# A change to a kernel

A Trainium2 kernel in Tile. Each change is traced through the code before it is run; then its result is given, and at the end why.

## The inputs

From the reference program:

~~~python
D_MODEL = 1024
BATCH = 1
SEQ = 256
DEPTH = 2
RET_HEADS = 4
RET_HEAD_DIM = 64
RET_WIDTH = RET_HEADS * RET_HEAD_DIM
RET_CHUNK = 128
SSM_GROUP_CH = 16
SSM_GROUPS = 16
SSM_WIDTH = SSM_GROUPS * SSM_GROUP_CH
SSM_STATE = 64
MLA_HEADS = 4
MLA_NOPE = 128
MLA_ROPE = 64
MLA_V = 128
MLA_QK = MLA_NOPE + MLA_ROPE
MLA_WIDTH = MLA_HEADS * MLA_V
MLA_Q_RANK = 256
MLA_KV_RANK = 128
ATTN_BLOCK = 128
D_MIX = RET_WIDTH + SSM_WIDTH + MLA_WIDTH
ROPE_DIM = 64
ROPE_BASE = 10000.0
D_FF = 3584
N_EXPERTS = 8
TOP_K = 2
MOE_BLOCK = 128
N_DENSE = (DEPTH + 1) // 2
N_MOE = DEPTH // 2
EPS = 1e-6
NEG_INF = -1e30
IN_SPLITS = (RET_WIDTH, RET_WIDTH, RET_WIDTH, RET_WIDTH, SSM_WIDTH, MLA_Q_RANK, MLA_KV_RANK, MLA_ROPE)
IN_COLS = sum(IN_SPLITS)
kernel_name = 'hybrid_retnet_s5_mla_moe_block'
~~~

The reference program's inputs, by name, type and shape:

~~~text
x: float32 [1, 256, 1024]
c: float32 [1, 1024]
positions: int32 [1, 256]
ada_w: float32 [2, 1024, 6144]
ada_b: float32 [2, 6144]
norm_pre_mix: float32 [2, 1024]
norm_post_mix: float32 [2, 1024]
norm_pre_ffn: float32 [2, 1024]
norm_post_ffn: float32 [2, 1024]
w_in: float32 [2, 1024, 1728]
ret_norm: float32 [2, 256]
ssm_a_re: float32 [2, 16, 64]
ssm_a_im: float32 [2, 16, 64]
ssm_b_re: float32 [2, 16, 64, 16]
ssm_b_im: float32 [2, 16, 64, 16]
ssm_c_re: float32 [2, 16, 16, 64]
ssm_c_im: float32 [2, 16, 16, 64]
ssm_d: float32 [2, 16, 16]
ssm_log_dt: float32 [2, 16]
ssm_glu_w: float32 [2, 256, 256]
ssm_glu_b: float32 [2, 256]
ssm_norm: float32 [2, 256]
mla_q_norm: float32 [2, 256]
mla_w_uq: float32 [2, 256, 768]
mla_kv_norm: float32 [2, 128]
mla_w_ukv: float32 [2, 128, 1024]
mla_norm: float32 [2, 512]
w_out: float32 [2, 1024, 1024]
ffn_w_gate: float32 [1, 1024, 3584]
ffn_w_up: float32 [1, 1024, 3584]
ffn_w_down: float32 [1, 3584, 1024]
moe_router: float32 [1, 1024, 8]
moe_w_gate: float32 [1, 8, 1024, 3584]
moe_w_up: float32 [1, 8, 1024, 3584]
moe_w_down: float32 [1, 8, 3584, 1024]
~~~

## The kernel

This version passes the check below. Parts that the changes do not touch are left out, as marked.

~~~python
import math
from contextlib import ExitStack
import numpy as np
import concourse.bass as bass
import concourse.tile as tile
from concourse import mybir
import concourse._compat as _compat
def _quiet(msg, *args, **kwargs):
    pass
_compat.warn_once_per_call_stack = _quiet
_compat.log.warn_once_per_call_stack = _quiet
F32 = mybir.dt.float32
F32R = mybir.dt.float32r
I32 = mybir.dt.int32
U32 = mybir.dt.uint32
AF = mybir.ActivationFunctionType
OP = mybir.AluOpType
AX = mybir.AxisListType
L = 2
D = 1024
DFF = 3584
NE = 8
EPS = 1e-6
IN_COLS = 1728
TWO_PI = 2.0 * math.pi
MAGIC = 1.5 * 2.0 ** 23
E32 = float(np.float32(math.e))
E_REST = math.log(math.e / E32)
def _parts_of_two_pi():
    out, rest = [], TWO_PI
    for _ in range(3):
        e = math.floor(math.log2(rest))
        q = 2.0 ** (e - 8)
        c = math.floor(rest / q) * q
        out.append(c)
        rest -= c
    out.append(float(np.float32(rest)))
    return out
PI_PARTS = _parts_of_two_pi()
C_ID, C_ONE, C_I32, C_E4, C_INV, C_MID, C_LT, C_IOTA, C_E8, C_MIX, C_CAUS, C_DEC = (
    0, 128, 256, 288, 292, 324, 324, 452, 580, 588, 588, 716)
C_END = C_DEC + 4 * 256
def shape_constants():
# ... lines 44 to 47 left out
    k[:, C_I32:C_I32 + 32] = np.tile(np.eye(32), (4, 1))
# ... lines 49 to 61 left out
PC_PRE_MIX, PC_PRE_FFN, PC_RET, PC_SSM, PC_QN, PC_KVN, PC_MLN, PC_GLB, PC_SSD, PC_ARE, PC_AIM, PC_LDT, PC_C, PC_N = (
    0, 16, 32, 36, 40, 44, 46, 54, 58, 62, 78, 94, 110, 118)
WIN = (('u', 1024, 256, 0, 8), ('m0', 1280, 448, 0, 4), ('m1', 1280, 448, 4, 8), ('q0', 0, 512, 0, 4),
       ('q1', 0, 512, 4, 8), ('v0', 512, 512, 0, 4), ('v1', 512, 512, 4, 8))
def lay_out(i):
    o = {'positions': i['positions'], 'k_const': shape_constants()}
    cols = lambda v: v.reshape(-1, 128).T
    pc = np.zeros((128, PC_N), np.float32)
    for off, v in ((PC_PRE_MIX, i['norm_pre_mix']), (PC_PRE_FFN, i['norm_pre_ffn']), (PC_RET, i['ret_norm']),
                   (PC_SSM, i['ssm_norm']), (PC_QN, i['mla_q_norm']), (PC_KVN, i['mla_kv_norm']),
# ... lines 72 to 74 left out
        v = cols(v)
        pc[:, off:off + v.shape[1]] = v
    o['k_par'] = pc
    s5 = np.zeros((L, 2, 64, 4, 8, 2, 16), np.float32)
    for j, v in enumerate((i['ssm_b_re'], i['ssm_b_im'])):
# ... lines 80 to 103 left out
    return {n: np.ascontiguousarray(v) for n, v in o.items()}
ORDER0 = ('xxBZxRZBBxMOxxZxxxNxONPxxxSPZZZZZZxxxMZZxxxxZxZxxxxxBZBBBBxOSSBZBxZMPxPxPZZZxMZZZxZZPZxZBx'
          'xxNxxxxSxPRMxxPxxxxOBBxSxPZRZSZSxPPMxZBxxBSxRZxPxONSxxBxxPBxxMxMxxxBSSOPBZMxPSxBxBxSxZxxBM'
          'RxSxxPMxRMBSxxxxRxMxBxOZxMxxMxxxxZBMSxBxRBSSMBOMBMMBBMxxMMBPORxS')
ORDER1 = ('PRxPRRBBxBBPBPPxxxOxSxxxxPxxPPxSPSRxBxxSxxOBxxBxPBRMBxxSPxxBBxxxSxORRPxMxxBBxxSSMxSMSMMORP'
          'BxPMMMSMBMBRBSMOBMMBxxBBxxBxxMOMPPRBPOOSxxx')
CST_PAD, ADP_PAD = 104, 48
class Null:
    def __getattr__(self, name):
        return self
    def __call__(self, *args, **kwargs):
        return self
    def __getitem__(self, key):
        return self
    def __iter__(self):
        return iter(())
    def __enter__(self):
        return self
    def __exit__(self, *args):
        return False
class Stream:
    def __init__(self, K, order=None):
        self.K, self.order, self.dry = K, order or [], order is None
        self.next, self.tiles, self.used = 0, {}, [0, 0, 0, 0]
    def pump(self):
        K = self.K
        while self.next < len(self.order):
            key, src, shapes, phase = self.order[self.next]
            if callable(src):
                if not K.places:
                    return
                src = src(K.places)
            free = [n > u for n, u in zip((K.NS, K.NSY, K.NSX if phase == K.phase else 0), self.used)]
            if True in free:
                where = free.index(True)
                t = (K.stg, K.stgy, K.stgx)[where].tile([128, 2048], F32, name="st")
            elif K.once:
                where, t = 3, K.once.pop()
            else:
                return
            self.used[where] += 1
            w = sum(k * n for k, n in shapes)
            K.nc.sync.dma_start(t[:, :w], src)
            views, o = [], 0
            for k, n in shapes:
                views.append(t[:, o:o + k * n].rearrange("p (k n) -> p k n", n=n))
                o += k * n
            self.tiles[key] = (views, where)
            self.next += 1
    def get(self, key, src, *shapes):
        if self.dry:
            self.order.append((key, src, shapes, self.K.phase))
            return [self.K.null] * len(shapes)
        self.pump()
        return self.tiles[key][0]
    def loaded(self, key):
        self.pump()
        return key in self.tiles
    def done(self, key):
        if self.dry:
            return
        self.used[self.tiles.pop(key)[1]] -= 1
        self.pump()
class Halves:
    def __init__(self, halves):
        self.halves = halves
    def __getitem__(self, i):
        n = self.halves[0].shape[1]
        return self.halves[i[1] // n][(i[0], i[1] % n) + i[2:]]
class Kernel:
    NS = 5
    NSX = NSY = 0
    stgx = stgy = once = None
    NH = 5
    NC = DFF // 512
    KINDS = 'sbbbbsss'
    TURNS = (0, 1, 2, 5, 3, 6, 4, 7)
    places = None
    def __init__(self, tc, a, dbg=None, order=None):
        self.a, self.dbg = a, dbg or {}
        self.null = Null()
        self.tc = tc if order is not None else self.null
        nc = self.nc = self.tc.nc
        self.T, self.V, self.S, self.G = nc.tensor, nc.vector, nc.scalar, nc.gpsimd
# ... lines 188 to 190 left out
        self.porder, self.wanted = [], set()
        if order is not None:
            order, self.porder = order
        self.stream = Stream(self, order)
    def dump(self, name, ap):
        if name in self.dbg:
            self.nc.sync.dma_start(self.a['dbg_' + name], ap)
    def bank(self, tag):
        return self.psum.tile([128, 512], F32, name=tag, bufs={'a': 4, 'b': 3, 'd': 1}[tag])
    def bg(self, n=1):
        for _ in range(n):
            if self.queue:
                self.queue.pop(0)()
    def split_half(self, raw, j, E=None):
        _, k, n = raw.shape
        k //= 2
        hi, lo = (self.spl.tile([128, 1024], F32R, name=name)[:, :k * n].rearrange("p (k n) -> p k n", n=n)
                  for name in ("wh", "wl"))
        src = raw[:, j * k:(j + 1) * k]
        self.S.copy(hi, src)
        (E or self.V).tensor_sub(lo, src, hi.bitcast(F32))
        return hi, lo
    def ahead(self, n=1, E=None):
        if self.stream.dry:
            return
        while n and self.pnext < 2 * len(self.porder):
            if self.plive >= self.NH or not self.stream.loaded(self.porder[self.pnext // 2]):
                return
            self.emit_split(E)
            n -= 1
    def emit_split(self, E=None):
        i, j = divmod(self.pnext, 2)
        key = self.porder[i]
        self.parts.setdefault(key, []).append(self.split_half(self.stream.tiles[key][0][0], j, E))
        self.plive += 1
        self.pnext += 1
        if j:
            self.stream.done(key)
    def want(self, key, src, k, n):
        if self.stream.dry and key not in self.wanted:
            self.wanted.add(key)
            self.stream.get(key, src, (k, n))
            self.porder.append(key)
    def w_piece(self, key, src, k, n):
        if self.stream.dry:
            self.want(key, src, k, n)
            return self.null, self.null
        self.stream.pump()
        while len(self.parts.get(key, ())) < 2:
            self.emit_split()
        return tuple(Halves(v) for v in zip(*self.parts[key]))
    def w_done(self, key, ahead=9):
        if self.stream.dry:
            return
        self.plive -= len(self.parts.pop(key))
        if ahead:
            self.ahead(ahead)
    def w_half(self, key, ahead=9):
        if self.stream.dry:
            return
        self.parts[key].pop(0)
        self.plive -= 1
        if ahead:
            self.ahead(ahead)
    def rpow(self, out, src, scale, n):
        self.V.tensor_scalar(out, src, scale, EPS, op0=OP.mult, op1=OP.add)
        self.G.tensor_tensor(out, out, self.mhalf[:, :n], op=OP.pow)
    def rsq2(self, ss):
        self.V.scalar_tensor_tensor(ss[:, 0:1], ss[:, 0:1], EPS, ss[:, 1:2], op0=OP.add, op1=OP.add)
        self.G.tensor_tensor(ss[:, 0:1], ss[:, 0:1], self.mhalf[:, :1], op=OP.pow)
    def wkt(self, shape, name, dt=F32, bufs=None):
        b = 4
        for n in shape[1:]:
            b *= n
        if b > 8192:
            raise ValueError(name)
        for lim, tag in ((4096, "h8"), (2048, "f4"), (1024, "f2"), (512, "f1")):
            if b > lim:
                t = self.wk.tile([128, 2 * lim // 4], dt, name=name, tag=tag, bufs=self.SLOTS[tag])
                return self.shaped(t, shape)
        return self.wk.tile(shape, dt, name=name, bufs=bufs or 1)
    def shaped(self, t, shape):
        w = 1
        for n in shape[1:]:
            w *= n
        v = t[:shape[0], :w]
        if len(shape) == 3:
            v = v.rearrange("p (a b) -> p a b", a=shape[1])
        elif len(shape) == 4:
            v = v.rearrange("p (a b c) -> p a b c", a=shape[1], b=shape[2])
        elif len(shape) == 5:
            v = v.rearrange("p (a b c d) -> p a b c d", a=shape[1], b=shape[2], c=shape[3])
        return v
    def setup(self):
        nc, a, cst = self.nc, self.a, self.cst
        cst.tile([128, CST_PAD], F32, name="cpad")
        self.adp.tile([128, ADP_PAD], F32, name="apad")
        kc = self.kc = cst.tile([128, C_MIX], F32, name="kc")
        self.km = self.adp.tile([128, C_END - C_MIX], F32, name="km")
        pc = self.pc = cst.tile([128, PC_N], F32, name="pc")
        nc.sync.dma_start(pc, a['k_par'])
        nc.sync.dma_start(kc[:, :C_MID], a['k_const'][:, :C_MID])
        pos = self.pos = self.adp.tile([128, 2], I32, name="pos")
        nc.scalar.dma_start(pos, a['positions'].rearrange("o (t p) -> p (o t)", p=128))
        self.load_layer(0, nc.scalar)
        self.x = cst.tile([128, 2, D], F32, name="x")
        self.rs = [cst.tile([128, 2], F32, name=f"rs{t}") for t in range(2)]
        self.dg = [self.adp.tile([128, 128], F32, name=f"dg{t}") for t in range(2)]
        nc.scalar.dma_start(self.x, a['x'])
        self.router = self.adp.tile([128, 8, 8], F32, name="router")
        self.ident = kc[:, C_ID:C_ID + 128]
        self.ones = kc[:, C_ONE:C_ONE + 128]
        self.mhalf = cst.tile([128, 8], F32, name="mhalf")
        self.G.memset(self.mhalf, -0.5)
        self.ebase = cst.tile([128, 8], F32, name="ebase")
        self.G.memset(self.ebase, E32)
        cs = cst.tile([128, 8], F32, name="cs")
        self.S.activation(cs, pc[:, PC_C:PC_C + 8], AF.Silu)
        self.c32 = self.adp.tile([128, 8, 32], F32, name="c32")
        self.V.tensor_copy(self.c32, cs[:, :, None].to_broadcast([128, 8, 32]))
        self.ldt = pc[:, PC_LDT:PC_LDT + 16]
    def setup_late(self):
        nc, a = self.nc, self.a
        nc.scalar.dma_start(self.kc[:, C_MID:], a['k_const'][:, C_MID:C_MIX])
        nc.scalar.dma_start(self.km, a['k_const'][:, C_MIX:])
        nc.scalar.dma_start(self.router.rearrange("p k e -> p (k e)"), a['router'])
    def rope_tables(self):
        cst, kc, pos = self.cst, self.kc, self.pos
        posf = self.adp.tile([128, 2], F32, name="posf")
# ... lines 320 to 325 left out
        self.cos2 = self.adp.tile([128, 2, 2, 32], F32, name="cos2")
        self.sin2 = self.adp.tile([128, 2, 2, 32], F32, name="sin2")
# ... lines 328 to 333 left out
    def sincos(self, x, n, sn, cs):
        V = self.V
# ... lines 336 to 348 left out
    def pexp(self, out, x, tmp, n):
        self.G.tensor_tensor(out, self.ebase[:, :n], x, op=OP.pow)
        self.V.tensor_scalar(tmp, x, E_REST, 1.0, op0=OP.mult, op1=OP.add)
        self.V.tensor_mul(out, out, tmp)
    def load_layer(self, l, q):
        t = self.P[l] = self.s5p.tile([128, 4, 8, 32], F32, name="s5par")
        q.dma_start(t.rearrange("p a g h -> p (a g h)"), self.a['k_s5'][l])
    def load_bias(self, l, u):
        t = self.b4[l, u] = self.adp.tile([128, 512], F32, name="b4", bufs=2)
        self.nc.gpsimd.dma_start(t, self.a['ada_b'][l, u][:, None, :].to_broadcast([4, 32, 512]))
    def ada_steps(self, l, u):
        state = {}
        gs = slice(64 * (u - 1), 64 * u)
        def piece(k):
            def f():
                if k == 0:
                    state['p'] = self.bank("d")
                    if u == 0:
                        self.m4 = self.adp.tile([128, 512], F32, name="m4")
# ... lines 368 to 375 left out
                for g in range(4):
                    self.T.matmul(state['p'][32 * g:32 * g + 32, :], self.c32[:, k, :],
                                  st[:, 0, g * 512:(g + 1) * 512], start=(k == 0), stop=(k == 7),
                                  skip_group_check=True)
                self.stream.done(key)
            return f
        def total():
            r = state['r'] = self.b4.pop((l, u))
            self.V.tensor_add(r, state['p'], r)
            if u:
                self.V.tensor_mul(r[gs], r[gs], self.m4[gs])
        def fin():
# ... lines 388 to 393 left out
            def rowb(g0, name):
                t = (self.adp if name == 'Gm' else self.cst).tile([128, 1024], F32, name=name)
                d = self.dram.tile([2, 512], F32, name="rowd")
                self.nc.gpsimd.dma_start(d, r[32 * g0:32 * g0 + 64:32, :])
                self.nc.gpsimd.dma_start(t, d.rearrange("a (o n) -> o (a n)", o=1).to_broadcast([128, 1024]))
                return t
            def put(key, g0, gain):
                t = self.cst.tile([128, 8], F32, name=key, bufs=2)
                tv, src = t.rearrange("p (g i) -> p g i", g=2), pcs[:, g0:g0 + 2]
                if gain is None:
                    self.V.tensor_copy(tv, src)
                else:
                    gn = self.pc[:, gain + 8 * l:gain + 8 * l + 8].rearrange("p (g i) -> p g i", g=2)
                    self.V.scalar_tensor_tensor(tv, src, 1.0, gn, op0=OP.add, op1=OP.mult)
                self.mod[l, key] = t
            if u == 0:
                put('Bm', 0, None)
                put('Am', 2, PC_PRE_MIX)
            elif u == 1:
                self.mod[l, 'Gm'] = rowb(0, "Gm")
                put('Bf', 2, None)
            else:
                put('Af', 0, PC_PRE_FFN)
                self.mod[l, 'Gf'] = rowb(2, "Gf")
                if l == L - 1:
                    self.fold_router(l)
        return [piece(i) for i in range(8)] + [total, fin]
    def s5_prep(self, l, E, E2, E3):
        V, T, S, P = self.V, self.T, self.S, self.P[l]
        tl = lambda shape, name: self.s5p.tile(shape, F32, name=name)
        par = self.pc[:, PC_ARE:PC_ARE + 32].rearrange("p (c l g) -> p l c g", c=2, l=2)[:, l]
        n8 = lambda name, n=1: tl([128, n, 8], "s5" + name)
        bc = lambda v, n: v[:, None].to_broadcast([128, n] + list(v.shape[1:]))
        dt, pr, r, tmp = n8("dt"), n8("pr", 2), n8("r"), n8("tmp")
        self.pexp(dt[:, 0], self.ldt[:, 8 * l:8 * l + 8], tmp[:, 0], 8)
        V.tensor_mul(pr, par, dt.to_broadcast([128, 2, 8]))
        self.pexp(r[:, 0], pr[:, 0], tmp[:, 0], 8)
        yield
        Q = tl([128, 5, 3, 2, 8], "Q")
        LP = Q[:, :, 1:3, 0]
        V.memset(Q[:, 4], 0.0)
        V.memset(Q[:, 4, 1], 1.0)
        pw = lambda k: Q[:, 4 - k]
        self.sincos(pr[:, 1], 8, pw(1)[:, 2, 1], pw(1)[:, 1, 1])
        V.tensor_mul(pw(1)[:, 1:3, 0], pw(1)[:, 1:3, 1], r.to_broadcast([128, 2, 8]))
        V.tensor_scalar(pw(1)[:, 0], pw(1)[:, 2], -1.0, None, op0=OP.mult)
        def cmul(o, x, y, q):
            V.tensor_mul(q[0], bc(x[:, 1], 2), y[:, 1:3])
            V.tensor_mul(q[1], bc(x[:, 2], 2), y[:, 0:2])
            V.tensor_add(o[:, 1:3], q[0], q[1])
            V.tensor_scalar(o[:, 0], o[:, 2], -1.0, None, op0=OP.mult)
# ... lines 445 to 473 left out
        BB = tl([128, 2, 8, 128], "BB")
        sq4 = lambda: (tl([128, 4, 4, 32], "q1"), tl([128, 4, 4, 32], "q2"))
        for c in range(2):
            for g4 in range(2):
                gs = slice(4 * g4, 4 * g4 + 4)
                pre = self.s5p.tile([128, 4, 4, 32], F32, name="pre", tag="s5x")
# ... lines 480 to 490 left out
        CZ = tl([128, 2, 5, 8, 32], "CZ")
# ... lines 492 to 507 left out
        TT = tl([128, 2, 4, 32], "TT")
# ... lines 509 to 521 left out
        W = tl([128, 2, 8, 64], "W")
# ... lines 523 to 542 left out
        R4 = self.s5p.tile([128, 8, 64], F32, name="R4", tag="s5x")
# ... lines 544 to 546 left out
    def norm(self, t, diag=True):
        ss = self.rs[t]
        sq = [self.wkt([128, 512], "nsq") for _ in range(2)]
        for h in range(2):
            self.S.activation(sq[h], self.x[:, t, h * 512:(h + 1) * 512], AF.Square, scale=D ** -0.5,
                              accum_out=ss[:, h:h + 1])
        self.rsq2(ss)
        if diag:
            self.V.tensor_scalar(self.dg[t], self.ident, ss[:, 0:1], None, op0=OP.mult)
    def turn_x(self, t, k4):
        p = self.bank("a")
        for k in range(4):
            kk = 4 * k4 + k
            self.T.matmul(p[:, k * 128:(k + 1) * 128], self.x[:, t, kk * 128:(kk + 1) * 128], self.dg[t],
                          start=True, stop=True)
        return p
    def gain_x(self, p, k4, A, B):
        hf = self.wkt([128, 4, 128], "hf")
        for k in range(4):
            kk = 4 * k4 + k
            src, a, b = p[:, k * 128:(k + 1) * 128], A[:, kk:kk + 1], B[:, kk:kk + 1]
            if k4:
                self.V.tensor_scalar(hf[:, k], src, a, b, op0=OP.mult, op1=OP.add)
            else:
                self.S.activation(hf[:, k], src, AF.Identity, bias=b, scale=a)
        return hf
    def parts_of_h(self):
        return self.wkt([128, 8, 256], "hh", F32R), self.wkt([128, 8, 256], "hl", F32R)
    def turn_h(self, t, A, B):
        ps = [self.turn_x(t, k4) for k4 in range(2)]
        return [self.gain_x(ps[k4], k4, A, B) for k4 in range(2)]
    def split_h(self, t, hf, parts):
        hh, hl = parts
        ts = slice(t * 128, (t + 1) * 128)
        for k4 in range(2):
            ks = slice(4 * k4, 4 * k4 + 4)
            self.S.copy(hh[:, ks, ts], hf[k4])
            self.V.tensor_sub(hl[:, ks, ts], hf[k4], hh[:, ks, ts].bitcast(F32))
    def enter(self, parts, A, B):
        self.end_post()
        hf = self.turn_h(0, A, B)
        yield
        self.end_norm()
        self.split_h(0, hf, parts)
        yield
        self.split_h(1, self.turn_h(1, A, B), parts)
    def end_post(self):
        if self.tail:
            self.drain(self.post(1, *self.tail))
    def end_norm(self, diag=True):
        if self.tail:
            self.norm(1, diag)
        self.tail = None
    def mm3(self, out, xh, xl, wh, wl, start, stop):
        self.T.matmul(out, xh, wh, start=start, stop=False, skip_group_check=True)
        self.T.matmul(out, xh, wl, start=False, stop=False, skip_group_check=True)
        self.T.matmul(out, xl, wh, start=False, stop=stop, skip_group_check=True)
    def rope(self, out, src, t, nh, tmp):
        V = self.V
        c = self.cos2[:, t][:, None].to_broadcast([128, nh, 2, 32])
        s = self.sin2[:, t][:, None]
        V.tensor_mul(out, src, c)
        for h in range(2):
            V.tensor_mul(tmp[:, :, h], src[:, :, 1 - h], s[:, :, h].to_broadcast([128, nh, 32]))
        V.tensor_add(out, out, tmp)
    def post(self, t, ys, gate, room=None):
        V, S = self.V, self.S
        ss = self.wkt([128, 2], f"pss{t}")
        hs = [slice(h * 512, (h + 1) * 512) for h in range(2)]
        temp = lambda i, name, h: room[i][:, hs[h]] if room else self.wkt([128, 512], name)
        yg = []
        for h in range(2):
            S.activation(temp(0, "psq", h), ys[h], AF.Square, scale=D ** -0.5, accum_out=ss[:, h:h + 1])
        for h in range(2):
            yg.append(temp(1, "pyg", h))
            V.tensor_mul(yg[h], ys[h], gate[:, hs[h]])
            if h == 0:
                self.rsq2(ss)
        for h in range(2):
            xs = self.x[:, t, hs[h]]
            V.scalar_tensor_tensor(xs, yg[h], ss[:, 0:1], xs, op0=OP.mult, op1=OP.add)
            yield
    def cat_parts(self, k0, srcs, gains, t=None):
        ts = slice(0, 256) if t is None else slice(t * 128, (t + 1) * 128)
        for k, (src, gain) in enumerate(zip(srcs, gains), k0):
            self.S.activation(self.ch[:, k, ts], src, AF.Copy, scale=gain)
        for k, (src, gain) in enumerate(zip(srcs, gains), k0):
            self.V.scalar_tensor_tensor(self.cl[:, k, ts], src, gain, self.ch[:, k, ts].bitcast(F32),
                                        op0=OP.mult, op1=OP.subtract)
    def mixer(self, l, order, chains):
        self.m = {}
        if l:
            self.want(('win', l, 'u'), self.a['win_u'][l], 8, 256)
        g = dict(P=self.ch_proj(l), S=self.ch_s5(l), M=self.ch_mla(l), R=self.ch_ret(l), O=self.ch_out(l),
                 B=self.ch_bg(), x=self.ch_ahead())
        g.update(chains)
        for c in order:
            next(g[c], None)
        left = list(chains) + list('PSMRBO')
        while left:
            left = [c for c in left if next(g[c], self) is not self]
    def ch_start(self):
        for t in range(2):
            self.norm(t)
            yield
        self.rope_tables()
        yield
        self.setup_late()
    def ch_bg(self):
        while len(self.queue) > self.keep:
            self.bg()
            yield
    def ch_ahead(self):
        while True:
            self.ahead(2)
            yield
    def proj_piece(self, l, i, ps):
        hh, hl = self.m['h']
        name, _, width, k0, k1 = WIN[i]
        key = ('win', l, name)
        wh, wl = self.w_piece(key, self.a['win_' + name][l], k1 - k0, width)
        for t in range(2):
            for k in range(k0, k1):
                s = slice(t * 128, (t + 1) * 128)
                self.mm3(ps[t][:, :width], hh[:, k, s], hl[:, k, s], wh[:, k % 4], wl[:, k % 4], k == 0, k == 7)
        self.w_done(key, 0)
    def ch_proj(self, l):
        V, S, T, G, wkt, m = self.V, self.S, self.T, self.G, self.wkt, self.m
# ... lines 675 to 739 left out
        V, S, T, wkt, m = self.V, self.S, self.T, self.wkt, self.m
# ... lines 741 to 773 left out
        st = wkt([128, 2, 8, 64], "st5")
# ... lines 775 to 842 left out
    def trade(self):
        self.c_s5.close()
        self.stgy = self.c_all.enter_context(self.tc.tile_pool(name="stgy", bufs=4, side="right"))
        self.NSY = 4
    def get_ukv(self, l):
        m = self.m
        if 'ukv' not in m:
            ukv, glu = self.stream.get(('ukv', l), self.a['ukv'][l], (1, 1024), (2, 256))
            m['ukv'], m['ukv_uses'] = (ukv[:, 0], glu), 2
        return m['ukv']
    def ukv_done(self, l):
        self.m['ukv_uses'] -= 1
        if not self.m['ukv_uses']:
            self.stream.done(('ukv', l))
    def ch_mla(self, l):
        V, S, T, wkt, m, kc = self.V, self.S, self.T, self.wkt, self.m, self.kc
# ... lines 859 to 993 left out
        V, S, T, wkt, m, kc = self.V, self.S, self.T, self.wkt, self.m, self.kc
# ... lines 995 to 1058 left out
        def part(k4, h, w, t):
            wh, wl = w
            s = slice(t * 128, (t + 1) * 128)
            for k in range(4 * k4, 4 * k4 + 4):
                self.mm3(ps[t][h], self.ch[:, k, s], self.cl[:, k, s], wh[:, k % 4], wl[:, k % 4],
                         k == 0, k == 7)
        def get(k4, h):
            return self.w_piece(('wout', l, k4, h), self.a['w_out'][l, k4, h], 4, 512)
# ... lines 1067 to 1086 left out
    def ffn_args(self, name, c, i, e=0):
        src = self.a[name]
        if e:
            at = lambda places: src[bass.ds(places[e], 1), c, i].rearrange("o p w -> (o p) w")
        else:
            at = src[0, c, i]
        return (('ffn', name, e, c, i), at, 4, 512)
    def raw_piece(self, name, c, i, e):
        key, src, k, n = self.ffn_args(name, c, i, e)
        return key, self.stream.get(key, src, (k, n))[0]
    def ffn_piece(self, name, c, i, e=0):
        p = self.ffn_args(name, c, i, e)
        return (p[0],) + tuple(self.w_piece(*p))
    def ffn_dense(self, l, side=None):
        V, S, T = self.V, self.S, self.T
# ... lines 1102 to 1108 left out
        ys = []
        NC = self.NC
        hT = {}
        def adv(n):
            for _ in range(n):
                if side is not None:
                    next(side, None)
# ... lines 1116 to 1132 left out
        def down_part(c, i, w, t, f):
            th, tlo = hT[c]
            s = slice(t * 128, (t + 1) * 128)
            self.mm3(ys[t][i], th[:, f, s], tlo[:, f, s], w[0][:, f], w[1][:, f], c == 0 and f == 0,
                     c == NC - 1 and f == 3)
        def down(c):
            for i in range(2):
                key, wh, wl = self.ffn_piece('fd', c, i)
                for f in range(4):
                    for t in range(2):
                        down_part(c, i, (wh, wl), t, f)
                    if f == 1:
                        self.w_half(key)
                self.w_done(key)
            hT.pop(c)
# ... lines 1148 to 1186 left out
    def fold_router(self, l):
        A, B = self.mod[l, 'Af'], self.mod[l, 'Bf']
        self.rw = self.cst.tile([128, 8, 8], F32, name="rw")
        self.rb = self.cst.tile([128, 8], F32, name="rb")
        t = self.wkt([128, 8, 8], "rbt")
        s = self.wkt([128, 8], "rbs")
        for o, m in ((self.rw, A), (t, B)):
            self.V.tensor_mul(o, self.router, m[:, :, None].to_broadcast([128, 8, 8]))
        self.V.tensor_reduce(s, t.rearrange("p k e -> p e k"), axis=AX.X, op=OP.add)
        p = self.bank("d")
        self.T.matmul(p[:, :8], self.ones, s, start=True, stop=True)
        self.V.tensor_copy(self.rb, p[:, :8])
    def route(self, A, B):
        V, S, T, G, kc, wkt = self.V, self.S, self.T, self.G, self.kc, self.wkt
        self.xnh = wkt([128, 2, D], "xnh", F32R)
        self.xnl = wkt([128, 2, D], "xnl", F32R)
        self.acc = wkt([128, 2, D], "acc")
        pl = self.bank("b")
        lg = wkt([128, 2, 8], "lg")
        def turned(t):
            hf = []
            for k4 in range(2):
# ... lines 1209 to 1213 left out
                v = p.rearrange("p (k t) -> p k t", k=4)
                if t and k4:
                    V.tensor_copy(hf[1], v)
                else:
                    S.copy(hf[k4], v)
            return hf
        def logits(t, hf):
            for kk in range(8):
                T.matmul(pl[:, t * 8:(t + 1) * 8], hf[kk // 4][:, kk % 4], self.rw[:, kk],
                         start=(kk == 0), stop=(kk == 7))
        def scaled(t):
            V.scalar_tensor_tensor(lg[:, t], pl[:, t * 8:(t + 1) * 8], self.rs[t][:, 0:1], self.rb,
                                   op0=OP.mult, op1=OP.add)
        def parts(t):
            r = self.rs[t][:, 0:1]
            S.activation(self.xnh[:, t], self.x[:, t], AF.Copy, scale=r)
            V.scalar_tensor_tensor(self.xnl[:, t], self.x[:, t], r, self.xnh[:, t].bitcast(F32),
                                   op0=OP.mult, op1=OP.subtract)
# ... lines 1232 to 1234 left out
        hf.append(turned(1))
        self.end_norm(False)
        self.ahead(1)
        parts(1)
# ... lines 1239 to 1254 left out
        M = wkt([128, 2, 8], "rM", F32R)
# ... lines 1256 to 1261 left out
        T.matmul(p[:, 0:8], lt, M[:, 0], start=True, stop=True)
        T.matmul(p[:, 8:16], ones, M[:, 0], start=True, stop=False)
        T.matmul(p[:, 8:16], lt, M[:, 1], start=False, stop=True)
        E = wkt([128, 6, 8], "rE")
        pm, wt, cnt = E[:, 2:4], E[:, 4:6], E[:, 1]
# ... lines 1267 to 1269 left out
        R = self.R = wkt([128, 7, 9], "rR")
# ... lines 1271 to 1273 left out
        p = self.bank("b")
        T.matmul(p[:, :8], ones, M[:, 0], start=True, stop=False)
        T.matmul(p[:, :8], ones, M[:, 1], start=False, stop=True)
        V.tensor_copy(cnt, p[:, :8])
        d = wkt([128, 2], "rd")
# ... lines 1279 to 1295 left out
        P = wkt([128, 8, 8], "rP")
# ... lines 1297 to 1300 left out
        RR = wkt([128, 6, 8, 8], "rRR")
# ... lines 1302 to 1305 left out
        for i, slots in ((0, 64.0), (1, 128.0), (5, 64.0), (8, 192.0)):
# ... lines 1307 to 1309 left out
    def know_places(self):
        if not self.stream.dry:
            sp = [mybir.EngineType.SP]
            self.places = [0] + [self.nc.values_load(self.ri[0:1, i:i + 1], engines=sp, min_val=0, max_val=NE - 1)
                                 for i in range(1, NE)]
            self.stream.pump()
    def onehots(self, at, n, w):
        g = self.wkt([128, 2, 256], "gm", F32R)
        iota = self.kc[:, C_IOTA:C_IOTA + w]
        for t in range(2):
            self.V.tensor_tensor(g[:, t, :n * w].rearrange("p (j s) -> p j s", j=n),
                                 iota[:, None].to_broadcast([128, n, w]),
                                 at[:, t, :, None].to_broadcast([128, n, w]), op=OP.is_equal)
        return g
    def gather(self, g, w, A, B, X, ahead=0):
        V, S, T = self.V, self.S, self.T
        hf = {}
        def first(d2):
            h = hf[d2] = X[0][:, 2 * d2:2 * d2 + 2] if len(X) == 1 else self.wkt([128, 2, 256], "hf")
            ps = [self.bank("a"), self.bank("a")]
            for dd in range(2):
# ... lines 1331 to 1341 left out
        def second(d2):
            h = hf.pop(d2)[:, :, :w]
            if len(X) == 2:
                hi, lo = (x[:, 2 * d2:2 * d2 + 2, :w] for x in X)
                S.copy(hi, h)
                V.tensor_sub(lo, h, hi.bitcast(F32))
# ... lines 1348 to 1355 left out
    def slot_side(self, g, j, w0, w1):
        T, S = self.T, self.S
        gs = [g[:, t, j * 128:(j + 1) * 128].bitcast(F32) for t in range(2)]
        p = self.bank("a")
        for t in range(2):
            T.transpose(p[:, t * 128:(t + 1) * 128], gs[t], self.ident)
        T.matmul(p[:, 256:257], gs[0], w0, start=True, stop=False)
        T.matmul(p[:, 256:257], gs[1], w1, start=False, stop=True)
        gt = self.wkt([128, 256], "gt", F32R)
        ws = self.wkt([128, 1], "ws", bufs=3)
        S.copy(gt, p[:, :256])
        S.copy(ws, p[:, 256:257])
        return gt, ws
    def half_up(self, p, X, wh, wl, i, half):
        for k in range(4):
            xh, xl = (x[:, 4 * i + k] for x in X)
            self.mm3(p, xh, xl, wh[:, k], wl[:, k], i == 0 and k == 0,
                     i == 1 and k == 3)
            if k == 1:
                half()
    def raw_up(self, p, x, w, i):
        for k in range(4):
            for t in range(2):
                self.T.matmul(p[64 * t:64 * t + 64, :256], x[:, 4 * i + k], w[:, k, 256 * t:256 * t + 256],
                              start=(i == 0 and k == 0), stop=(i == 1 and k == 3), skip_group_check=True)
    def raw_turn(self, h):
        p = self.bank("a")
        for j in range(2):
            self.T.transpose(p[:, j * 128:(j + 1) * 128], h[:, j * 128:(j + 1) * 128], self.ident)
        ht = self.wkt([128, 2, 128], "hts", bufs=2)
        self.S.copy(ht, p[:, :256].rearrange("p (j n) -> p j n", j=2))
        return ht
    def raw_down(self, y, ht, ws, first, last):
        for f in range(4):
            s = slice(64 * (f // 2), 64 * (f // 2) + 64)
            for i in range(2):
                self.T.matmul(y[64 * i:64 * i + 64, :], ht[:, f % 2, s], ws[i][:, f], start=(first and f == 0),
                              stop=(last and f == 3), skip_group_check=True)
    def turn(self, h):
        p = self.bank("a")
        for f in range(4):
            self.T.transpose(p[:, f * 128:(f + 1) * 128], h[:, f * 128:(f + 1) * 128], self.ident)
        th = self.wkt([128, 4, 128], "th", F32R)
        tl = self.wkt([128, 4, 128], "tl", F32R)
        pv = p.rearrange("p (f t) -> p f t", f=4)
        self.S.copy(th, pv)
        self.V.tensor_sub(tl, pv, th.bitcast(F32))
        return th, tl
    def half_down(self, y, ht, wh, wl, first, last, half):
        for f in range(4):
            self.mm3(y, ht[0][:, f], ht[1][:, f], wh[:, f], wl[:, f], first and f == 0, last and f == 3)
            if f == 1:
                half()
    def y_parts(self, y, ws):
        yh = self.wkt([128, 512], "yh", F32R)
        yl = self.wkt([128, 512], "yl", F32R)
        self.S.activation(yh, y, AF.Copy, scale=ws[:, 0:1])
        self.V.scalar_tensor_tensor(yl, y, ws[:, 0:1], yh.bitcast(F32), op0=OP.mult, op1=OP.subtract)
        return yh, yl
    def scatter(self, yp, gt, h, first=False, rs=slice(0, 128)):
        def step(t):
            def f():
                p = self.bank("a")
                for i in range(2):
                    self.T.matmul(p, gt[rs, t * 128:(t + 1) * 128], yp[i][rs], start=(i == 0), stop=(i == 1))
                a = self.acc[:, t, h * 512:(h + 1) * 512]
                if first:
                    self.V.tensor_copy(a, p)
                else:
                    self.V.tensor_add(a, a, p)
            return f
        return [step(t) for t in range(2)]
    def moe(self, l):
        V, S, T = self.V, self.S, self.T
        A, B = self.mod[l, 'Af'], self.mod[l, 'Bf']
        route = self.route(A, B)
        next(route)
        NC = self.NC
        small = lambda r: self.KINDS[r] == 's'
        order = self.TURNS
        xg, gts, ys, over = {}, {}, {}, []
        def big_x(r, n):
            X = [self.wkt([128, 8, 256], name, F32R) for name in ("xgh", "xgl")]
            for j in range(n):
                xg[r + j] = [x[:, :, j * 128:(j + 1) * 128] for x in X]
            return self.gather(self.onehots(self.pm[:, :, r:r + n], n, 128), n * 128, A, B, X)
        def small_x(r, n):
            if r:
                x = self.wk.tile([128, 8, n * 64], F32, name="xs")
            else:
                x = self.acc.rearrange("p t d -> p (t d)")[:, :512].rearrange("p (k n) -> p k n", k=8)
            for j in range(n):
                xg[r + j] = x[:, :, j * 64:(j + 1) * 64]
            return self.gather(self.onehots(self.pm[:, :, r:r + n], n, 64), n * 64, A, B, [x])
        def side(r):
            n, w = (2, 64) if small(r) else (1, 128)
            g = self.onehots(self.pm[:, :, r:r + 1].to_broadcast([128, 2, n]), n, w)
            gts[r] = self.slot_side(g, 0, self.wt[:, 0, r:r + 1], self.wt[:, 1, r:r + 1])
        def up(name, r, c, ahead=9):
            p = self.bank("a")
            for i in range(2):
                if small(r):
                    key, w = self.raw_piece(name, c, i, r)
                    self.raw_up(p, xg[r], w, i)
                    self.stream.done(key)
                else:
                    key, wh, wl = self.ffn_piece(name, c, i, r)
                    self.half_up(p, xg[r], wh, wl, i, lambda: self.w_half(key))
                    self.w_done(key)
            return p
        self.drain(small_x(0, 1))
        gens = {}
        def advance(name, make):
            def f():
                if name not in gens:
                    gens[name] = make()
                next(gens[name], None)
            return f
        work = {(0, 0): [lambda: self.drain(route)],
                (0, 1): [lambda: over.extend(self.overflow_list()), self.know_places],
                (0, 2): [advance('s', lambda: small_x(5, 3))] * 3, (0, 3): [advance('s', lambda: small_x(5, 3))] * 3}
        for r in order:
            work.setdefault((r, 5 if r != order[0] else 6), []).append(lambda r=r: side(r))
        for at, b in ((0, 1), (5, 3)):
            for c in (4, 5) if at == 0 else (2, 3):
                work.setdefault((at, c), []).extend([advance(b, lambda b=b: big_x(b, 2))] * 3)
        turns = [(r, c) for r in order for c in range(NC)]
        prev, pend, last = None, [], len(turns) - 1
        banks = {}
        free = 'b' + 'dbbb' + 'b' + 'db' + 'b' + 'db' + 'b'
        i = 0
        for r in order:
            n = 1 if small(r) else 2
            banks[r], i = free[i:i + n], i + n
        def scattered(r):
            gt, ws = gts[r]
            if small(r):
                yp = self.y_parts(ys[r][0], ws)
                for h in range(2):
                    pend.extend(self.scatter(yp, gt, h, r == 0, slice(64 * h, 64 * h + 64)))
        for n in range(len(turns) + 1):
            cur = turns[n] if n <= last else None
            todo = list(work.get(cur, ()))
            if cur:
                r, c = cur
                w = 256 if small(r) else 512
                pg = up('mg', r, c)
                sg = self.wkt([128, 512], "sg")[:, :w]
                S.activation(sg, pg[:, :w], AF.Silu)
            if pend:
                pend.pop(0)()
            elif todo:
                todo.pop(0)()
            if prev is not None:
                pr, pc, ph = prev
                ht = (self.raw_turn if small(pr) else self.turn)(ph)
            if cur:
                pu = up('mu', r, c)
                h = self.wkt([128, 512], "h")[:, :w]
                V.tensor_mul(h, sg, pu[:, :w])
                if small(r) and c == NC - 1 and n < last:
                    self.ahead(4)
            for _ in range(2):
                if pend:
                    pend.pop(0)()
            for f in todo:
                f()
            if prev is not None:
                if pc == 0:
                    ys[pr] = [self.bank(t) for t in banks[pr]]
                if small(pr):
                    ps = [self.raw_piece('md', pc, i, pr) for i in range(2)]
                    self.raw_down(ys[pr][0], ht, [w for _, w in ps], pc == 0, pc == NC - 1)
                    for key, _ in ps:
                        self.stream.done(key)
                else:
                    for i in range(2):
                        key, wh, wl = self.ffn_piece('md', pc, i, pr)
                        self.half_down(ys[pr][i], ht, wh, wl, pc == 0, pc == NC - 1, lambda: self.w_half(key))
                        self.w_done(key)
                        if pc == NC - 1:
                            gt, ws = gts[pr]
                            pend.extend(self.scatter(self.y_parts(ys[pr][i], ws), gt, i))
                if pc == NC - 1:
                    scattered(pr)
                    for d in (xg, gts, ys):
                        d.pop(pr)
            if cur:
                prev = (r, c, h)
        while pend:
            pend.pop(0)()
        self.overflow(A, B, *over)
        o = self.a['out'].rearrange("o (t p) d -> p (o t) d", p=128)
        room = [self.wkt([128, 2, D], name) for name in ("psq", "pyg")]
        for t in range(2):
            hs = [slice(h * 512, (h + 1) * 512) for h in range(2)]
            post = self.post(t, [self.acc[:, t, h] for h in hs], self.mod[l, 'Gf'], [r[:, t] for r in room])
            for h, _ in zip(hs, post):
                self.nc.sync.dma_start(o[:, t, h], self.x[:, t, h])
        self.dump(f'xf{l}', self.x.rearrange("p t n -> p (t n)"))
    def overflow_list(self):
        V, wkt = self.V, self.wkt
        over, cum, sel = wkt([128, 9], "over"), wkt([128, 9], "cum"), wkt([128, 9], "osel")
        lst = wkt([128, 5], "olst")
        ni = wkt([128, 1], "oni", I32)
        V.tensor_tensor(over, self.cnt, self.R[:, 6], op=OP.is_gt)
        V.tensor_tensor_scan(cum, self.ones[:, 0:9], over, 0.0, op0=OP.mult, op1=OP.add)
        V.memset(lst, 0.0)
        for i in range(4):
            V.scalar_tensor_tensor(sel, cum, float(i + 1), over, op0=OP.is_equal, op1=OP.mult)
            V.tensor_mul(sel, sel, self.kc[:, C_IOTA:C_IOTA + 9])
            V.tensor_reduce(lst[:, i:i + 1], sel, axis=AX.X, op=OP.add)
        V.tensor_copy(ni, cum[:, 8:9])
        return lst, ni
    def overflow(self, A, B, lst, ni):
        V, S, T, nc, wkt = self.V, self.S, self.T, self.nc, self.wkt
        NC = DFF // 512
        e9 = self.kc[:, C_IOTA:C_IOTA + 9]
        if self.stream.dry:
            return
        n = nc.values_load(ni[0:1, 0:1], min_val=0, max_val=4)
        with self.tc.For_i(0, n):
            oh, o7 = wkt([128, 9], "ooh"), wkt([128, 7], "oo7")
            o79 = wkt([128, 7, 9], "oo79")
            V.tensor_scalar(oh, e9, lst[:, 0:1], None, op0=OP.is_equal)
            V.tensor_mul(o79, self.R, oh[:, None].to_broadcast([128, 7, 9]))
            V.tensor_reduce(o7, o79, axis=AX.X, op=OP.add)
            ei = wkt([128, 1], "oei", I32)
            V.tensor_copy(ei, o7[:, 0:1])
            e = nc.values_load(ei[0:1, 0:1], engines=[mybir.EngineType.SP], min_val=0, max_val=NE - 1)
            pe, we = wkt([128, 2], "ope"), o7[:, 4:6]
            V.tensor_scalar(pe, o7[:, 2:4], o7[:, 6:7], None, op0=OP.subtract)
            g = wkt([128, 2, 256], "gm", F32R)
            for t in range(2):
                V.tensor_scalar(g[:, t, 0:128], self.kc[:, C_IOTA:C_IOTA + 128], pe[:, t:t + 1], None,
                                op0=OP.is_equal)
            X = [wkt([128, 8, 256], name, F32R)[:, :, :128] for name in ("xgh", "xgl")]
            self.drain(self.gather(g, 128, A, B, X))
            gt, ws = self.slot_side(g, 0, we[:, 0:1], we[:, 1:2])
            def piece(name, c, i, k, n):
                raw = self.stg.tile([128, 2048], F32, name="st")
                nc.sync.dma_start(raw, self.a[name][bass.ds(e, 1), c, i].rearrange("o p w -> (o p) w"))
                raw = raw.rearrange("p (k n) -> p k n", n=n)
                return (Halves(v) for v in zip(*(self.split_half(raw, j) for j in range(2))))
            y = [self.bank("b"), self.bank("b")]
            none = lambda: None
            for c in range(NC):
                ps = []
                for w in ('mg', 'mu'):
                    p = self.bank("a")
                    for i in range(2):
                        wh, wl = piece(w, c, i, 4, 512)
                        self.half_up(p, X, wh, wl, i, none)
                    ps.append(p)
                sg, h = wkt([128, 512], "sg"), wkt([128, 512], "h")
                S.activation(sg, ps[0], AF.Silu)
                V.tensor_mul(h, sg, ps[1])
                ht = self.turn(h)
                for i in range(2):
                    wh, wl = piece('md', c, i, 4, 512)
                    self.half_down(y[i], ht, wh, wl, c == 0, c == NC - 1, none)
            for i in range(2):
                for f in self.scatter(self.y_parts(y[i], ws), gt, i):
                    f()
            V.tensor_copy(oh[:, 0:4], lst[:, 1:5])
            V.tensor_copy(lst[:, 0:4], oh[:, 0:4])
    def drain(self, gen):
        for _ in gen:
            pass
    def pools(self, ctx, wk_slots, nsx=0):
        self.SLOTS = wk_slots
        tc = self.tc
        self.wk = ctx.enter_context(tc.tile_pool(name="wk", bufs=1, reuse_waits="tile"))
        for tag, n in (("h8", 2048), ("f4", 1024), ("f2", 512), ("f1", 256)):
            if wk_slots[tag]:
                self.wk.tile([128, n], F32, name=tag + "0", tag=tag, bufs=wk_slots[tag])
        self.NSX = nsx
        if nsx:
            self.stgx = ctx.enter_context(tc.tile_pool(name="stgx", bufs=nsx, reuse_waits="tile"))
    def run(self, upto=9):
        tc = self.tc
        with ExitStack() as ctx:
            pool = lambda **k: ctx.enter_context(tc.tile_pool(**k))
# ... lines 1639 to 1643 left out
            ctx.enter_context(tc.manual_schedule())
            self.P, self.mod, self.s5, self.b4 = {}, {}, {}, {}
            self.tail = None
            self.c_all, self.c_s5 = ctx, ctx.enter_context(ExitStack())
            self.s5p = self.c_s5.enter_context(tc.tile_pool(name="s5p", bufs=1, side="right"))
            with ExitStack() as c5:
                self.adp = c5.enter_context(tc.tile_pool(name="adp", bufs=1))
# ... lines 1651 to 1678 left out
    def first_layer(self, upto):
# ... lines 1680 to 1688 left out
        if upto in (12, 34):
            self.NC = 2
        self.phase += 1
        with ExitStack() as c1:
# ... lines 1693 to 1700 left out
def build(tc, a, dbg=None, upto=9):
    dry = Kernel(tc, a, dbg)
    dry.run(upto)
    K = Kernel(tc, a, dbg, (dry.stream.order, dry.porder))
    K.run(upto)
    return K
def kernel(**inputs):
    import concourse.bacc as bacc
    from concourse.bass_utils import run_bass_kernel_spmd
    nc = bacc.Bacc("TRN2", target_bir_lowering=False, num_devices=1)
    arrays, a = {}, {}
    for name, v in lay_out({n: np.asarray(v) for n, v in inputs.items()}).items():
        arrays[f"in_{name}"] = v
        a[name] = nc.dram_tensor(f"in_{name}", v.shape, mybir.dt.from_np(v.dtype), kind="ExternalInput").ap()
    a['out'] = nc.dram_tensor("out_x", (1, 256, D), F32, kind="ExternalOutput").ap()
# ... lines 1716 to 1720 left out
~~~

## The check

Each version is built for the chip and then run in the instruction-level simulator with its race detector on. The run must end, and the outputs must be finite and agree with the reference within bounds. A version can fail by a data race, a semaphore race, a deadlock, NaN or inf, wrong values, a read of memory that it has not written, or a refusal by the build. The simulator fills memory that was never written with NaN and refuses most reads of bytes that still belong to an earlier tile. Tile gives a tile its slot at its first write; tiles of one tag take their slots in the order in which the code first writes them, while other ready work may be reordered; a deadlock over slots is found when the kernel is built. The race detector takes semaphore waits and drains, with what follows from them, as order. Queue order serves between TensorE's matmuls and transposes, except in the row-tile case below; on another engine it does not order a compute instruction's write after an earlier compute instruction's read, whatever the distance. It also counts as data races, when nothing orders them, two engines on one PSUM bank and 32-partition quadrant, reads included; two matmuls from different row tiles of one tiling mode into one bank and quadrant; and two Pool instructions in which different Q7 cores both read or both write the same 16 partitions, the cores being counted from each operand's start partition. A wait on an engine's compute instruction covers its earlier compute instructions. Most reads of SBUF or PSUM bytes last written under another tensor's name are refused, padding included.

## Change 1, to the kernel above

~~~diff
--- before.py
+++ after.py
@@ -1509,6 +1509,15 @@
             if prev is not None:
                 pr, pc, ph = prev
                 ht = (self.raw_turn if small(pr) else self.turn)(ph)
+                if not cur:
+                    while pend:
+                        pend.pop(0)()
+                    self.overflow(A, B, *over)
+                    sums = [[self.bank("a"), self.bank("a")], [self.bank("a"), self.bank("d")]]
+                    for t in range(2):
+                        for i in range(2):
+                            T.matmul(sums[t][i], self.ident, self.acc[:, t, i * 512:(i + 1) * 512], start=True,
+                                     stop=False, skip_group_check=True)
             if cur:
                 pu = up('mu', r, c)
                 h = self.wkt([128, 512], "h")[:, :w]
@@ -1536,20 +1545,26 @@
                         if pc == NC - 1:
                             gt, ws = gts[pr]
                             pend.extend(self.scatter(self.y_parts(ys[pr][i], ws), gt, i))
-                if pc == NC - 1:
+                if pc == NC - 1 and not cur:
+                    gt, ws = gts[pr]
+                    yp = self.y_parts(ys[pr][0], ws)
+                    for t in range(2):
+                        for i in range(2):
+                            rs = slice(64 * i, 64 * i + 64)
+                            for k in range(2):
+                                T.matmul(sums[t][i], gt[rs, t * 128:(t + 1) * 128], yp[k][rs], start=False,
+                                         stop=(k == 1), skip_group_check=True)
+                elif pc == NC - 1:
                     scattered(pr)
                     for d in (xg, gts, ys):
                         d.pop(pr)
             if cur:
                 prev = (r, c, h)
-        while pend:
-            pend.pop(0)()
-        self.overflow(A, B, *over)
         o = self.a['out'].rearrange("o (t p) d -> p (o t) d", p=128)
         room = [self.wkt([128, 2, D], name) for name in ("psq", "pyg")]
         for t in range(2):
             hs = [slice(h * 512, (h + 1) * 512) for h in range(2)]
-            post = self.post(t, [self.acc[:, t, h] for h in hs], self.mod[l, 'Gf'], [r[:, t] for r in room])
+            post = self.post(t, sums[t], self.mod[l, 'Gf'], [r[:, t] for r in room])
             for h, _ in zip(hs, post):
                 self.nc.sync.dma_start(o[:, t, h], self.x[:, t, h])
         self.dump(f'xf{l}', self.x.rearrange("p t n -> p (t n)"))
~~~

### Trace

1. The diff, in order.
 - Hunk 1, in the last trip only (`not cur`): drains `pend`, calls `overflow`, takes four PSUM tiles (three tagged `a`, one `d`), and copies `acc` into them with identity matmuls, `start=True, stop=False`.
 - Hunk 2a: for the last expert, replaces `scattered(pr)` by `y_parts` and eight matmuls accumulating into `sums`.
 - Hunk 2b: removes the final `pend` loop and the later `overflow`.
 - Hunk 2c: `post` reads `sums[t]` instead of `acc`.

2. Which expert is last? `TURNS = (0, 1, 2, 5, 3, 6, 4, 7)` and `KINDS = 'sbbbbsss'`, so it is r=7, small. With `NC = DFF // 512` = 7 there are 56 turns, last=55. Trip 0 has cur=(0,0) and prev None. A middle trip, n=28, has cur=(3,0) and prev=(5,6): it takes the `elif` and scatters as before. Trip 56 has cur None and prev=(7,6,h). Both new branches run there exactly once, so `sums` exists before use and before `post`.

3. Is any contribution lost? Expert 4's last products enter `pend` in trip 49; each later trip pops up to three items, and `while pend: pend.pop(0)()` empties the rest. The last expert's contribution was `gt[rs, t*128:...]` against `yp[i][rs]`, with rs=64h onward and output half h. The new code uses the same rs for half i and sums k=0,1 over yh, yl. Overflow adds into `acc` before the identity reads it. The totals are the same four halves.

4. Does the open bank of expert 7 survive `overflow`? The `free` string is b d b b b b d b b d b b. It deals 0:b, 1:db, 2:bb, 5:b, 3:db, 6:b, 4:db, 7:b. At trip 56 `ys[7][0]` holds one b with steps pc 0..5 summed. Overflow's `y = [self.bank("b"), self.bank("b")]` brings b to exactly 3 of 3. Their `start=True` clears only their own 2 KiB banks, by the Trainium skill's "PSUM — Partial Sum Buffer", so the partial sum keeps its bits. Expert 4's b was read out by `y_parts` at trip 49, and expert 6's earlier, so the third slot can be had.

5. Banks for `sums`: `raw_turn` took one a, released by its `S.copy`. The a tiles of overflow end within it. Three a tiles out of 4 then fit. The d was last `ys[4][0]`, whose readers are the `y_parts` of trip 49. Nothing after takes an a, b or d: `raw_down` writes the existing y, and `y_parts` and `post` take none. The slots close without a cycle.

6. Staging: could `piece` in overflow starve? The two `md` pieces (pc=6, r=7) may be loaded already and are read only after the loop. Even if both lie in `stg`, `NS = 5` leaves three. Each `piece` takes one raw tile and is finished with it after its two splits. The split parts of big experts are all released by `w_done` before, as r=7 uses raw pieces. The stream order is unchanged, because the dry run records `md` from the same calls and overflow returns on `stream.dry`.

7. SBUF work slots newly held across overflow: `ht` is [128,2,128], 1024 bytes, which `wkt` puts under tag f1 whatever `bufs=2` says. `gt` of expert 7 is also 1024 bytes, f1. Overflow's own `gt` is a third f1 tile, while previously neither of the others was live there. If f1 had two slots, overflow's gt would wait on matmuls behind the loop, and the build would find a deadlock. The value of `wk_slots['f1']` lies in left-out lines of run or first_layer, so this cannot be settled on the printed code. `ws` has `bufs=3` against two live. For f2 (`gm`, `hf`, `sg`, `h`, `th`, `tl`, `yh`, `yl`) nothing new stays live: `h` of the last turn is finished once `raw_turn` has transposed it. For h8, `acc`, `xnh`, `xnl`, `xgh`, `xgl` are as before, and `room` comes after.

8. Legality of the identity matmul: `self.ident` is F32 in `kc`, `acc` is F32 in SBUF, N=512, one bank. Both operands have one dtype. `out = ident.T @ acc` = acc. The following matmuls have both operands F32R, and the products land in fp32 PSUM. `start=True` over 128 partitions and 512 columns sets all bits, so `start=False` adds. The seed goes through the PE, as the same PSUM page requires of a non-zero seed. `turn_x` multiplies F32 by F32 as well, with a scaled diagonal, so the precision demanded is no greater.

9. Row tiles: `sums[t][1]` receives a K=128 matmul and then K=64 ones at partition 64. Is this two row tiles of one mode? No: the first spans all rows, and the two later ones (k=0,1) share row tile 64. `sums[t][0]` gets only row tile 0. Does anything order the K=128 write before the K=64 ones beyond the queue? The latter need `yp`, whose ScalarE and VectorE writers wait on `raw_down`, issued after the identity matmuls; a wait covers earlier TensorE instructions. That chain closes it.

10. `post` now reads PSUM: `S.activation(..., ys[h], AF.Square, ...)` and `V.tensor_mul(yg[h], ys[h], gate[:, hs[h]])` touch the same bank from two engines, reads included in the check. Both accesses go to one tile, and Tile serialises same-bank pairs of two engines within a tensor. The multiplication has one PSUM input, the gate being SBUF, and each output goes to `room` in SBUF. The scatter's final matmul precedes both by data dependence.

11. The loop in overflow now stands amid open work: pending `md` loads, `ht`, `gts[7]`, `ys[7]`. The default back edge drains and resets semaphores between all-engine barriers, with Tile creating the waits. `ni` and `lst` come from `overflow_list` in trip 1, long before. With n=0 the body is skipped and `acc` is already fully written. In the dry run `sums` is made of Null objects and `gts[7]` is a tuple, so unpacking works.

12. Weighing: the sums agree, b peaks at exactly three, and a and d suffice. The riskiest new access is the K=64 accumulation onto the identity-seeded bank, closed by the `yp` dependence behind `raw_down`. The remaining doubt is the unseen f1 slot count, which would give a deadlock. The printed lines show no failure, so a pass is forecast.

Verdict before the run: it passes the check (chance of passing: 77 in 100).

### Result

The version deadlocked.

~~~text
DeadlockException: Deadlock detected!
Tile st_12010 (needed by I-11901, BassTileLoopBlock from kernel.py::1592) is waiting for a slot of tag 'st' (without tag= or offset=, a tile's tag is its name) of pool 'stg' (bufs=5); only 1 of that tag's slots is held (by st_11781), but this control-flow block can't start until as many are free as its body uses.
If the tiles on a line above must be live at the same time, raise bufs= for their tag or give some of them another tag.
  line 1731, in kernel: with tile.TileContext(nc) as tc:
~~~

## Trying a fix

The message concerns the `For_i` of `overflow`: its body writes `st` tiles through `piece`, and the block starts only once as many slots of `stg` are free as the body uses. One of 5 is held, by `st_11781`, likely a last `md` piece of expert 7. `Stream.pump` loads such pieces early, and only `raw_down` with `self.stream.done(key)` ends them. Hunk 1 placed `self.overflow(A, B, *over)` ahead of that point, so loop and piece wait for each other. Step 6 counted slots for one `piece` at a time, not for the whole block. A repair can run the loop after the last `md` release and before `acc` seeds `sums`. The last expert's own branch is the place, ahead of its `y_parts`, so that `yh` and `yl` hold no f2 slots.

~~~diff
--- before.py
+++ after.py
@@ -1510,13 +1510,4 @@
                 pr, pc, ph = prev
                 ht = (self.raw_turn if small(pr) else self.turn)(ph)
-                if not cur:
-                    while pend:
-                        pend.pop(0)()
-                    self.overflow(A, B, *over)
-                    sums = [[self.bank("a"), self.bank("a")], [self.bank("a"), self.bank("d")]]
-                    for t in range(2):
-                        for i in range(2):
-                            T.matmul(sums[t][i], self.ident, self.acc[:, t, i * 512:(i + 1) * 512], start=True,
-                                     stop=False, skip_group_check=True)
             if cur:
                 pu = up('mu', r, c)
@@ -1547,4 +1538,12 @@
                             pend.extend(self.scatter(self.y_parts(ys[pr][i], ws), gt, i))
                 if pc == NC - 1 and not cur:
+                    while pend:
+                        pend.pop(0)()
+                    self.overflow(A, B, *over)
+                    sums = [[self.bank("a"), self.bank("a")], [self.bank("a"), self.bank("d")]]
+                    for t in range(2):
+                        for i in range(2):
+                            T.matmul(sums[t][i], self.ident, self.acc[:, t, i * 512:(i + 1) * 512], start=True,
+                                     stop=False, skip_group_check=True)
                     gt, ws = gts[pr]
                     yp = self.y_parts(ys[pr][0], ws)
~~~

No staged piece now spans the loop. Across it remain one b bank, leaving two of 3 for `y`, and expert 7's `gt` and `ws`. `gt` already shared f1 with `ht`, so at least two slots exist and the body needs one. The new risk is that `yp` no longer orders the K=128 seeds before the K=64 matmuls. Queue order must serve there; these are different tiling modes, so a pass is likelier than not. Chance of passing: 80 in 100.

The patched version passed the check.

The run confirms that running `overflow` after the last `self.stream.done(key)` cures the deadlock; the patched version was not run on a chip. It gives up having the overflow loop and the seeding of `sums` stand ahead of the last `raw_down`, but `post` still reads the sums from PSUM. The check also accepts the K=128 seeds followed by the K=64 matmuls without the `yp` chain.

## Why change 1 failed

The deciding rule comes from the message: a control-flow block is placed whole, and it cannot start until its tag has as many slots free as its body uses. The body of `self.tc.For_i(0, n)` makes 42 `piece` calls (seven `c`, six pieces each) over `NS = 5` slots. One held slot was enough to block it, so the body evidently counts all 5. Before the change `overflow` came after every `stream.done`, so nothing was held in `stg`.

On a chip. The build stops while the instructions are being ordered, so no program exists and nothing reaches a chip.

The trace in hindsight. Step 6 went wrong. It saw that the `md` pieces "may be loaded already and are read only after the loop", then closed with "`NS = 5` leaves three". That counts slots as straight-line code would. It assumed, without checking, that a loop body can run on whatever slots remain. Asking what the block must own at its start would have exposed the cycle.

Step 11 listed "pending `md` loads" as open work across the loop, but checked them only against barriers and semaphores, not against the slots that the block needs. Step 12 then named the unseen `f1` count as the remaining doubt and said that the printed lines show no failure, though they show that staged pieces may be held across the block.

Step 7 looked for a slot deadlock in `f1`, while the message names only `st`. The patched version keeps expert 7's `gt` across the loop but not `ht`, so its pass does not settle that step's count of three. The bank count of step 4 holds in the patched version, with one `b` held and two used by the body.

To carry over. When a dynamic loop is moved ahead of the last reader of a tile, check every tag that its body allocates: slots held across the loop plus all the slots the body uses must fit in `bufs`, even where the body could rotate through fewer.
